# A change to a kernel

A Trainium2 kernel in raw Bass. Each change is traced through the code before it is run; then its result is given, and at the end why.

## The inputs

From the reference program:

~~~python
D_MODEL = 2048
BATCH = 1
SEQ = 256
DEPTH = 1
DEC_BATCH = 1
DEC_SEQ = 64
PAST_LEN = 256
CHUNK = 64
Q_BLOCK = 128
ATT_HEADS = 8
ATT_HD = 64
ATT_WIDTH = ATT_HEADS * 2 * ATT_HD
ROPE_DIM = ATT_HD // 4
ROPE_THETA = 500000.0
SSM_WIDTH = D_MODEL - ATT_WIDTH
SSM_P = 16
SSM_GROUPS = SSM_WIDTH // SSM_P
SSM_N = 64
DT_MIN = 0.001
DT_MAX = 0.1
IN_WIDTH = 3 * ATT_WIDTH + SSM_WIDTH
PEER_HEADS = 8
PEER_KEYS = 128
PEER_EXPERTS = PEER_KEYS * PEER_KEYS
PEER_QDIM = 256
PEER_HALF = PEER_QDIM // 2
PEER_TOPK = 16
PEER_BLOCK = 128
EPS = 1e-6
NEG_INF = -1e30
kernel_name = 'hymba_diffattn_s5_peer_stream_step'
~~~

The reference program's inputs, by name, type and shape:

~~~text
x_prompt: float32 [1, 256, 2048]
x_sample: float32 [1, 64, 2048]
cache_k: float32 [1, 1, 256, 8, 2, 64]
cache_v: float32 [1, 1, 256, 8, 128]
state_ssm_re: float32 [1, 1, 64, 64]
state_ssm_im: float32 [1, 1, 64, 64]
norm1_g: float32 [1, 2048]
w_in: float32 [1, 2048, 4096]
q_norm_g: float32 [1, 64]
k_norm_g: float32 [1, 64]
lambda_q1: float32 [1, 64]
lambda_k1: float32 [1, 64]
lambda_q2: float32 [1, 64]
lambda_k2: float32 [1, 64]
subln_g: float32 [1, 128]
ssm_a_re: float32 [1, 64, 64]
ssm_a_im: float32 [1, 64, 64]
ssm_log_dt: float32 [1, 64]
ssm_b_re: float32 [1, 64, 64, 16]
ssm_b_im: float32 [1, 64, 64, 16]
ssm_c_re: float32 [1, 64, 16, 64]
ssm_c_im: float32 [1, 64, 16, 64]
ssm_d: float32 [1, 1024]
w_glu: float32 [1, 1024, 1024]
b_glu: float32 [1, 1024]
w_out: float32 [1, 2048, 2048]
norm2_g: float32 [1, 2048]
w_peer_q: float32 [1, 2048, 2048]
peer_keys: float32 [1, 8, 2, 128, 128]
peer_u: float32 [1, 16384, 2048]
peer_v: float32 [1, 16384, 2048]
~~~

## The kernel

This version passes the check below. Parts that the changes do not touch are left out, as marked.

~~~python
import math
import numpy as np
import concourse.bass as bass
from concourse import mybir
from contextlib import ExitStack
F32 = mybir.dt.float32
F32R = mybir.dt.float32r
BF16 = mybir.dt.bfloat16
U32 = mybir.dt.uint32
I32 = mybir.dt.int32
ALU = mybir.AluOpType
ACT = mybir.ActivationFunctionType
AX = mybir.AxisListType
P = 128
D = 2048
T_PROMPT, T_SAMPLE = 256, 64
T = T_PROMPT + T_SAMPLE
TILES = [(0, 128), (128, 128), (256, 64)]
NT = len(TILES)
DC = D // P
COLS = 512
BLOCK = 2048
HEADS, HD = 8, 64
PAST = 256
SSM_W, SSM_P, GROUPS, SSM_N = 1024, 16, 64, 64
GP = GROUPS // 2
# ... lines 27 to 32 stand in the diff
LAM_INIT = 0.8 - 0.6 * math.exp(-0.3 * 0)
SLOTS = 4
SECTIONS = 4
SEC = PK // SECTIONS
TOK = T // SEC
LOW = -3.0e38
# ... lines 39 to 45 left out
def build(nc, io):
    ctx = ExitStack()
    def sb(name, shape, dt=F32):
        return ctx.enter_context(nc.sbuf_tensor(name, shape, dt))
    def sem(name):
        return ctx.enter_context(nc.semaphore(name))
    with ctx:
        ARENA = 43590
        ring = sb("ring", [P, SLOTS, BLOCK])
        ident = sb("ident", [P, P])
# ... lines 56 to 59 left out
        with ExitStack() as front:
            xT = front.enter_context(nc.sbuf_tensor("xT", [P, DC, T], F32))[:, :, :]
        with ExitStack() as front:
            front.enter_context(nc.sbuf_tensor("arena_before_xn2T", [P, 12288], F32))
            xn2T = front.enter_context(nc.sbuf_tensor("xn2T", [P, DC, T], F32))[:, :, :]
            front.enter_context(nc.sbuf_tensor("arena_before_gates", [P, 23184 - 17408], F32))
# ... lines 66 to 70 left out
        psum = ctx.enter_context(nc.psum_tensor("psum", [P, 8, COLS], F32))
# ... lines 72 to 78 left out
        def at(word, *dims):
            n = math.prod(dims)
            assert word + n <= ARENA, (word, dims)
            r = arena[:, word:word + n]
            if len(dims) == 2:
                return r.rearrange("p (a b) -> p a b", a=dims[0])
            if len(dims) == 3:
                return r.rearrange("p (a b c) -> p a b c", a=dims[0], b=dims[1])
            return r
        def spread(ap, *shape):
            return ap.broadcast_to(list(shape))
# ... lines 90 to 93 left out
        h0 = stat(2 * GP)
        skip = stat(GROUPS)
        lam_in = stat(4, HD)
        ssq, var, rstd = stat(NT), stat(NT), stat(NT)
# ... lines 98 to 104 left out
        WX = [at(17408, GP, 128), at(21504, GP, 128)]
        tmp_big = at(0, GP, 128)
        bbar = [at(4096, 512), at(4608, 512)]
        PWR, PWI = at(14336, 9, GP), at(14624, 9, GP)
        prm = at(14912, 3, GP)
        sm_ = [at(15008 + 32 * i, GP) for i in range(11)]
        smi = at(15008 + 32 * 11, GP)
        bcin = at(25600, 4, 512)
        nci = at(27648, 512)
        AJR, AJI = at(28160, 8, GP), at(28416, 8, GP)
        CA = [at(29696, GP, 128), at(25600, GP, 128)]
        tmp_ca = [at(33792, GP, 128), at(37888, GP, 128)]
        k7 = at(42016, 1024)
        Tm = at(33792, STEP, 1024)
        mask = at(43040, 2, 256)
        dmask = at(43552, 16)
        qkT = at(0, 16, T)
        ckT, cv = at(5120, HEADS, PAST), at(7168, 2, 1024)
        sm = at(9216, 2, 2, T)
        wT = at(10496, 2, 3, 128)
        o_tok = at(11264, NT, 1024)
        sq_head = at(5120, 2048)
# ... lines 127 to 141 stand in the diff
        bglu = at(20480, 1024)
        x2 = at(0, NT, D)
        xn2 = at(6144, NT, D)
        qT = at(17408, HC, T)
        keys = at(22528, D)
        sc = at(10240, NT, D)
# ... lines 148 to 170 left out
        gpart = ex(28320, 480, BF16).rearrange("p (a b) -> p a b", a=3)
        gsum = ex(28800, TOK * SEC)
        x3 = ex(0, NT * D).rearrange("p (a b) -> p a b", a=NT)
        def a_block(s):
            return B_EXP + 2 * SEC * s
        def b_block(s, half):
# ... lines 177 to 183 stand in the diff
            ovar ostd o_ready x_in xs ug_tr ug wt_tr wt f_mm f_out hp hc h_out y_mm y_gl y_save y_in
            yT_tr y_hi y_lo glu_mm glu_b glu_s s_ready mix_tr mix_hi mix_lo x_re out_mm out_x bg
            ssq2 var2 std2 xn2 tr2 xn2T keys x_hi pq_mm qT sc_mm sc_out gmx gex picks pick_tr pickT
            x_lo w_hi w_lo w_used one eq gs_mm gs_out h_g e_w g_lo g_hi e_o e_acc x_sv x_bk fin_tr fin y_out dve act pool rec""".split()
        S = {n: sem(n) for n in names}
        class Chain:
            def __init__(self, eng, name):
                self.eng, self.sem, self.n = eng, S[name], 0
            def add(self, ins):
                self.n += 1
                ins.then_inc(self.sem, 1)
            def wait(self):
                self.eng.wait_ge(self.sem, self.n)
            def __call__(self, ins):
                self.add(ins)
                self.wait()
        block = ctx.enter_context(nc.Block())
        CONSTS = [(ident[:, :], io["ident"]), (g1, io["norm1_g"]), (g2, io["norm2_g"]),
                  (iota, io["iota"].partition_broadcast(P)), (rope, io["rope"]), (qk_g[:, 0, :], io["q_g"].partition_broadcast(P)),
                  (qk_g[:, 1, :], io["k_g"].partition_broadcast(P)), (sub_g, io["sub_g"].partition_broadcast(P)),
                  (h0[:, 0:GP], io["h0_re"]), (h0[:, GP:], io["h0_im"]), (dmask, io["dmask"]),
                  (skip, io["skip"])] + [
                      (lam_in[:, i, :], io[n].partition_broadcast(P)) for i, n in enumerate(("lq1", "lq2", "lk1", "lk2"))]
        S5IN = [(prm[:, 0, :], io["a_re"]), (prm[:, 1, :], io["a_im"]), (prm[:, 2, :], io["log_dt"])] + [
            (bcin[:, i, :], io[n]) for i, n in enumerate(("b_re", "b_im", "c_re", "c_im"))]
        ALL_CONSTS = 16 * len(CONSTS)
        @block.sync
        def _(sp):
            for n, (t0, r) in enumerate(TILES):
                sp.dma_start(x_tok[0:r, n, :], io["x"][t0:t0 + r, :]).then_inc(S[f"x{n}"], 16)
            def turn(source, first, base, i, free=True):
                for s in range(SLOTS):
                    src = io[source][bass.ds(i * SLOTS + (first + s), 1)].rearrange("o p n -> (o p) n")
                    if free:
                        sp.wait_ge(S["w_lo"], i * (4 * SLOTS) + 4 * (base + s - SLOTS + 1))
                    sp.dma_start(ring[:, s, :], src).then_inc(S[f"slot{s}"], 16)
            turn("w_in", 0, B_IN, 0, free=False)
            with sp.Fori(1, N_IN // SLOTS // 2) as i:
                turn("w_in", 0, B_IN, i)
            sp.wait_ge(S["in_out"], 2 * NT)
            for n, (t0, r) in enumerate(TILES):
                sp.dma_start(io["u_tmp"][t0:t0 + r, :], proj[0:r, 0, n, :]).then_inc(S["u_saved"], 16)
            with sp.Fori(N_IN // SLOTS // 2, N_IN // SLOTS) as i:
# ... lines 227 to 229 left out
            for n, (t0, r) in enumerate(TILES):
                sp.dma_start(io["k_all"][t0:t0 + r, :], proj[0:r, 2, n, :]).then_inc(S["k_out"], 16)
            sp.wait_ge(S["in_out"], 8 * NT)
            for n, (t0, r) in enumerate(TILES):
                sp.dma_start(io["v_all"][t0:t0 + r, :], proj[0:r, 3, n, :]).then_inc(S["v_out"], 16)
# ... lines 235 to 237 left out
            sp.dma_start(ckT, io["cache_k"]).then_inc(S["cache"], 16)
            for b in range(2):
                sp.dma_start(cv[:, b, :], io["cache_v"][b * P:(b + 1) * P, :]).then_inc(S["cache"], 16)
            sp.wait_ge(S["pv"], NT * HEADS)
            sp.wait_ge(S["v_out"], 16 * NT)
            sp.dma_start(X[0:CH, :], io["u_tmp"].rearrange("(c i) n -> c (i n)", i=STEP)).then_inc(S["xs"], 16)
            with sp.Fori(0, N_OUT // SLOTS) as i:
# ... lines 245 to 247 left out
            for n, (t0, r) in enumerate(TILES):
                sp.dma_start(io["x_tmp"][t0:t0 + r, :], x2[0:r, n, :]).then_inc(S["x_sv"], 16)
            with sp.Fori(1, N_PQ // SLOTS) as i:
                turn("w_pq", 0, B_PQ, i)
            for s in range(SECTIONS):
                with sp.Fori(0, SEC // SLOTS) as i:
                    turn("peer_u", s * SEC, a_block(s), i)
                with sp.Fori(0, SEC // SLOTS) as i:
# ... lines 256 to 258 left out
            for n, (t0, r) in enumerate(TILES):
                sp.dma_start(x3[0:r, n, :], io["x_tmp"][t0:t0 + r, :]).then_inc(S["x_bk"], 16)
            for n, (t0, r) in enumerate(TILES):
                sp.wait_ge(S["fin"], 4 * (n + 1))
                sp.dma_start(io["y"][t0:t0 + r, :], x3[0:r, n, :]).then_inc(S["y_out"], 16)
            sp.wait_ge(S["y_out"], 16 * NT)
        @block.gpsimd
        def _(pool):
            for dst, src in S5IN:
                pool.dma_start(dst, src).then_inc(S["s5in"], 16)
            def low_parts(first, end):
                with pool.Fori(first // SLOTS, end // SLOTS) as i:
# ... lines 271 to 277 left out
            pool.dma_start(mask, io["mask"]).then_inc(S["mask"], 16)
            pool.wait_ge(S["s5w"], 1)
            four = (P, GP, STEP, SSM_P)
            def cols(ap):
                return ap.rearrange("p g (j n) -> p g j n", j=STEP)
            def steps(ap):
                return spread(ap.rearrange("p j g -> p g j").unsqueeze(3), *four)
            def chans(ap):
                return spread(ap.rearrange("p (g n) -> p g n", g=GP).unsqueeze(2), *four)
            rr, ri, cre, cim, ncim = steps(AJR), steps(AJI), chans(bcin[:, 2, :]), chans(bcin[:, 3, :]), chans(nci)
            pool.tensor_tensor(cols(CA[0]), rr, cre, ALU.mult).then_inc(S["ca"], 1)
            pool.tensor_tensor(cols(tmp_ca[0]), ri, cim, ALU.mult).then_inc(S["ca"], 1)
            pool.wait_ge(S["ca"], 2)
            pool.tensor_tensor(CA[0], CA[0], tmp_ca[0], ALU.subtract).then_inc(S["ca"], 1)
            pool.tensor_tensor(cols(tmp_ca[1]), ri, cre, ALU.mult).then_inc(S["ca"], 1)
# ... lines 293 to 323 stand in the diff
            for n, (t0, r) in enumerate(TILES):
                pool.dma_start(x2[0:r, n, :], io["x"][t0:t0 + r, :]).then_inc(S["x_re"], 16)
            pool.dma_start(keys, io["keys"]).then_inc(S["keys"], 16)
            low_parts(B_GLU, B_EXP + 2 * PK)
        @block.scalar
        def _(act):
            chain = Chain(act, "act")
            for dst, src in CONSTS:
                act.dma_start(dst, src).then_inc(S["consts"], 16)
            for n, (t0, r) in enumerate(TILES):
                act.wait_ge(S[f"x{n}"], 16)
                act.activation(sq_full[0:r, :], x_tok[0:r, n, :], ACT.Square, accum_out=ssq[0:r, n:n + 1]).then_inc(S["ssq"], 1)
                act.wait_ge(S["ssq"], n + 1)
            for n, (t0, r) in enumerate(TILES):
                act.wait_ge(S["var"], n + 1)
                act.activation(var[0:r, n:n + 1], var[0:r, n:n + 1], ACT.Sqrt).then_inc(S["std"], 1)
            def high_rows(src, ready, hi_s):
                for m in range(12):
                    n, j = divmod(m, 4)
                    t0, r = TILES[n]
                    act.wait_ge(S[ready], m + 1)
                    act.activation(x_parts[:, 0, 4 * j:4 * j + 4, t0:t0 + r], src[:, 4 * j:4 * j + 4, t0:t0 + r],
                                   ACT.Copy).then_inc(S[hi_s], 1)
            def high(i, b, turn=SLOTS):
                k = b % SLOTS
                act.wait_ge(S[f"slot{k}"], i * (16 * turn // SLOTS) + 16 * (b // SLOTS + 1))
                for q in range(4):
                    if not (isinstance(i, int) and i == b == 0):
                        act.wait_ge(S["w_used"], i * (4 * turn) + (4 * b + q - 3))
                    act.activation(w_parts[:, q, 0, :], ring[:, k, 512 * q:512 * (q + 1)], ACT.Copy).then_inc(S["w_hi"], 1)
            high_rows(xT, "xT", "x1_hi")
# ... lines 355 to 364 left out
            def evac_in(i, c2):
                for n, (t0, r) in enumerate(TILES):
                    dst = proj[0:r, bass.ds(i, 1), n, c2 * COLS:(c2 + 1) * COLS].rearrange("p o n -> p (o n)")
                    act.wait_ge(S["in_mm"], i * (2 * NT) + (c2 * NT + n + 1))
                    act.activation(dst, psum[0:r, 3 * c2 + n, :], ACT.Copy).then_inc(S["in_out"], 1)
# ... lines 370 to 373 left out
            act.wait_ge(S["s5w"], 1)
            with act.Fori(1, 3) as i:
# ... lines 376 to 389 left out
                    act.wait_ge(S["hvar"], n + 1)
                    act.activation(hv[0:r, :], hv[0:r, :], ACT.Sqrt).then_inc(S["hstd"], 1)
            evac_in(3, 1)
            for n, (t0, r) in enumerate(TILES):
                for j in range(4):
                    act.wait_ge(S["qk_tr"], 4 * n + j + 1)
# ... lines 396 to 401 stand in the diff
                act.wait_ge(S["w_tr"], u + 1)
# ... lines 403 to 409 stand in the diff
            for u in range(NT * HEADS):
                n, h = divmod(u, HEADS)
                r, kk = TILES[n][1], keys_of[n]
                for c in range(2):
                    act.wait_ge(S["s_mx"], u + 1)
                    act.activation(sm[0:r, u % 2, c, 0:kk], sm[0:r, u % 2, c, 0:kk], ACT.Exp,
                                   bias=nb[0:r, u % 2, c:c + 1], scale=HD ** -0.5,
# ... lines 417 to 423 stand in the diff
            for q in range(16):
                act.wait_ge(S["wt_tr"], q + 1)
                if q >= 2:
                    act.wait_ge(S["f_mm"], q - 1)
                act.activation(WTs[:, q % 2, :], bank(6 + q % 2), ACT.Copy).then_inc(S["wt"], 1)
                if q in (2, 5, 8):
# ... lines 430 to 439 stand in the diff
                for g4 in range(4):
                    ins = act.activation(dst[:, 8 * (q // 2) + 2 * g4 + q % 2], psum[0:CH, q % 8, 128 * g4:128 * g4 + 128].rearrange("p (j n) -> p j n", j=STEP),
                                         ACT.Gelu_apprx_tanh)
                ins.then_inc(S["y_gl"], 1)
            high(0, B_GLU)
            for n, (t0, r) in enumerate(TILES):
                for j in range(2):
                    act.wait_ge(S["yT_tr"], 2 * n + j + 1)
                    act.activation(x_parts[:, 0, 4 * j:4 * j + 4, t0:t0 + r],
                                   bank(2 * n + j).rearrange("p (a b) -> p a b", a=4)[:, :, 0:r], ACT.Copy).then_inc(S["y_hi"], 1)
# ... lines 450 to 457 left out
            for n, (t0, r) in enumerate(TILES):
                for j in range(4):
                    act.wait_ge(S["mix_tr"], 4 * n + j + 1)
                    act.activation(x_parts[:, 0, 4 * j:4 * j + 4, t0:t0 + r],
                                   bank((4 * n + j) % 8).rearrange("p (a b) -> p a b", a=4)[:, :, 0:r], ACT.Copy).then_inc(S["mix_hi"], 1)
            for b in range(1, SLOTS):
                high(0, B_OUT + b)
            with act.Fori(1, N_OUT // SLOTS) as i:
# ... lines 466 to 468 left out
            for n, (t0, r) in enumerate(TILES):
                act.wait_ge(S["out_x"], 9 + n + 1)
                act.activation(xn2[0:r, n, :], x2[0:r, n, :], ACT.Square, accum_out=ssq[0:r, n:n + 1]).then_inc(S["ssq2"], 1)
                act.wait_ge(S["ssq2"], n + 1)
            for n, (t0, r) in enumerate(TILES):
                act.wait_ge(S["var2"], n + 1)
                act.activation(var[0:r, n:n + 1], var[0:r, n:n + 1], ACT.Sqrt).then_inc(S["std2"], 1)
            high_rows(xn2T, "xn2T", "x_hi")
            def queries_out(c):
                act.wait_ge(S["w_used"], 4 * B_PQ + 16 * (c + 1))
                for k in range(4):
                    act.activation(qT[:, 4 * c + k, :], bank(4 * (c % 2) + k, T), ACT.Copy).then_inc(S["qT"], 1)
            def scores_out(c):
                for n, (t0, r) in enumerate(TILES):
                    act.wait_ge(S["sc_mm"], NT * c + n + 1)
                    act.activation(sc[0:r, n, COLS * c:COLS * (c + 1)], psum[0:r, 4 * (c % 2) + n, :], ACT.Copy).then_inc(S["sc_out"], 1)
# ... lines 485 to 537 left out
        def _(dve):
            chain = Chain(dve, "dve")
            def tt(out, a, b, op):
                return dve.tensor_tensor(out, a, b, op)
            def var_of(dst, src, n):
                return dve.tensor_scalar(dst, src, 1.0 / n, EPS, ALU.mult, ALU.add)
            def norm_rows(src, dst, ssq_s, var_s, std_s, xn_s):
                for n, (t0, r) in enumerate(TILES):
                    dve.wait_ge(S[ssq_s], n + 1)
                    var_of(var[0:r, n:n + 1], ssq[0:r, n:n + 1], D).then_inc(S[var_s], 1)
                for n, (t0, r) in enumerate(TILES):
                    dve.wait_ge(S[std_s], n + 1)
                    chain(dve.reciprocal(rstd[0:r, n:n + 1], var[0:r, n:n + 1]))
                    dve.tensor_scalar(dst[0:r, n, :], src[0:r, n, :], rstd[0:r, n:n + 1], None, ALU.mult).then_inc(S[xn_s], 1)
            def gain_out(dst, gain, tr_s, out_s):
                for n, (t0, r) in enumerate(TILES):
                    for j in range(4):
                        dve.wait_ge(S[tr_s], 4 * n + j + 1)
                        tt(dst[:, 4 * j:4 * j + 4, t0:t0 + r],
                           bank((4 * n + j) % 8).rearrange("p (a b) -> p a b", a=4)[:, :, 0:r],
                           spread(gain[:, 4 * j:4 * j + 4].unsqueeze(2), P, 4, r), ALU.mult).then_inc(S[out_s], 1)
            norm_rows(x_tok, x_tok, "ssq", "var", "std", "xn")
            dve.wait_ge(S["consts"], ALL_CONSTS)
            gain_out(xT, g1, "tr1", "xT")
            def low_rows(src_of, hi_s, lo_s, quads=4):
                for m in range(quads * NT):
# ... lines 564 to 566 left out
                    part = (slice(None), slice(4 * j, 4 * j + 4), slice(t0, t0 + r))
                    tt(x_parts[:, 1][part], src_of(m, r, part), x_parts[:, 0][part].bitcast(F32), ALU.subtract).then_inc(S[lo_s], 1)
# ... lines 569 to 572 left out
            dve.tensor_reduce(lam2, lam_in[:, 0:2, :], AX.X, ALU.add).then_inc(S["lam_e"], 1)
# ... lines 574 to 577 left out
            mag, half, full = sm_[0], sm_[1], sm_[2]
# ... lines 579 to 588 left out
            dve.tensor_scalar(half, ang, 0.5, None, ALU.mult).then_inc(S["s5dt"], 1)
# ... lines 590 to 610 left out
            def times(outr, outi, ar, ai, br, bi, tmp):
                chain(tt(outr, ar, br, ALU.mult))
                chain(tt(tmp, ai, bi, ALU.mult))
                chain(tt(outr, outr, tmp, ALU.subtract))
                chain(tt(outi, ar, bi, ALU.mult))
                chain(tt(tmp, ai, br, ALU.mult))
                chain(tt(outi, outi, tmp, ALU.add))
            for k in (1, 2, 4):
                shape = (P, k, GP)
                by = (spread(AJR[:, k - 1:k, :], *shape), spread(AJI[:, k - 1:k, :], *shape))
# ... lines 621 to 645 left out
            a8r, a8n = a8[:, 0:64], a8[:, 64:128]
# ... lines 647 to 650 left out
            dve.sem_inc(S["s5w"], 1)
            dve.wait_ge(S["in_out"], 6 * NT)
            dve.wait_ge(S["u_saved"], 16 * NT)
            for n, (t0, r) in enumerate(TILES):
# ... lines 655 to 666 left out
                half = (r, 2, 16, 8)
# ... lines 668 to 674 left out
                chain(tt(b, m[2], m[3], ALU.add))
                dve.sem_inc(S["qk_ready"], 1)
            keys_of = [128, 256, 320]
            def head_out(u):
                n, h = divmod(u, HEADS)
                r = TILES[n][1]
                dve.wait_ge(S["pv"], u + 1)
                dve.tensor_copy(o_tok[0:r, n, 128 * h:128 * h + 128], psum[0:r, 6 + u % 2, 0:128]).then_inc(S["o_out"], 1)
            dve.wait_ge(S["mask"], 16)
            dve.wait_ge(S["k_out"], 16 * NT)
            units = NT * HEADS
            for u in range(units + 3):
                scores, weights = u < units, 1 <= u <= units
                if scores:
                    n = u // HEADS
                    r, kk, b = TILES[n][1], keys_of[n], u % 2
                    dst, src = sm[0:r, b, :, 0:kk], psum[0:r, 2 * b:2 * b + 2, 0:kk]
# ... lines 692 to 694 left out
                    if n < 2:
                        tt(dst, src, spread(mask[0:r, n:n + 1, 0:kk], r, 2, kk), ALU.add).then_inc(S["s_sm"], 1)
                    else:
                        dve.tensor_copy(dst, src).then_inc(S["s_sm"], 1)
                if u >= 3:
                    head_out(u - 3)
                if weights:
                    wn = (u - 1) // HEADS
                    wr, wk, wb = TILES[wn][1], keys_of[wn], (u - 1) % 2
                    e0, e1 = sm[0:wr, wb, 0, 0:wk], sm[0:wr, wb, 1, 0:wk]
                if scores:
                    dve.wait_ge(S["s_sm"], u + 1)
                    chain.add(dve.tensor_reduce(mx[0:r, b, :], dst, AX.X, ALU.max))
                if weights:
                    dve.wait_ge(S["s_exp"], 2 * u)
                    chain.add(dve.reciprocal(rz[0:wr, wb, :], z[0:wr, wb, :]))
# ... lines 711 to 713 left out
                if weights:
                    chain.add(tt(rz[0:wr, wb, 1:2], rz[0:wr, wb, 1:2], nlam[0:wr], ALU.mult))
                    chain.add(dve.tensor_scalar(e0, e0, rz[0:wr, wb, 0:1], None, ALU.mult))
                    chain.wait()
                    dve.scalar_tensor_tensor(e0, e1, rz[0:wr, wb, 1:2], e0, ALU.mult, ALU.add).then_inc(S["w_ready"], 1)
            dve.wait_ge(S["o_out"], units)
            dve.wait_ge(S["xs"], 16)
            Xv = X[0:CH, :].rearrange("p (i g n) -> p g i n", i=STEP, g=GROUPS)
            for k in range(8):
# ... lines 723 to 728 stand in the diff
                chain(tt(sq, o, o, ALU.mult))
                chain(dve.tensor_reduce(hs[0:r, 0:HEADS], sq, AX.X, ALU.add))
                var_of(hv[0:r, 0:HEADS], hs[0:r, 0:HEADS], 2 * HD).then_inc(S["ovar"], 1)
                dve.wait_ge(S["ostd"], n + 1)
                chain(dve.reciprocal(hr[0:r, 0:HEADS], hv[0:r, 0:HEADS]))
                chain(dve.tensor_scalar(hr[0:r, 0:HEADS], hr[0:r, 0:HEADS], 1.0 - LAM_INIT, None, ALU.mult))
                chain(tt(o, o, spread(hr[0:r, 0:HEADS].unsqueeze(2), r, HEADS, 2 * HD), ALU.mult))
                tt(o, o, spread(sub_g[0:r].unsqueeze(1), r, HEADS, 2 * HD), ALU.mult).then_inc(S["o_ready"], 1)
            dve.wait_ge(S["f_mm"], 16)
            for ri in range(2):
                for b in range(3):
                    k = min(12, GP - 12 * b)
# ... lines 741 to 767 stand in the diff
                for n, (t0, r) in enumerate(TILES):
                    dve.wait_ge(S["glu_mm"], 3 * c + n + 1)
                    cc = slice(c * COLS, (c + 1) * COLS)
                    tt(z_tok[0:r, n, cc], psum[0:r, 3 * c + n, :], bglu[0:r, cc], ALU.add).then_inc(S["glu_b"], 1)
            dve.wait_ge(S["y_in"], 16 * NT)
            dve.wait_ge(S["glu_s"], 2 * NT)
            for n, (t0, r) in enumerate(TILES):
                tt(z_tok[0:r, n, :], z_tok[0:r, n, :], y_tok[0:r, n, :], ALU.mult).then_inc(S["s_ready"], 1)
            low_rows(from_bank, "mix_hi", "mix_lo")
            dve.wait_ge(S["x_re"], 16 * NT)
            for c in range(4):
                for n, (t0, r) in enumerate(TILES):
                    dve.wait_ge(S["out_mm"], 3 * c + n + 1)
                    xx = x2[0:r, n, c * COLS:(c + 1) * COLS]
                    tt(xx, psum[0:r, 3 * (c % 2) + n, :], xx, ALU.add).then_inc(S["out_x"], 1)
            norm_rows(x2, xn2, "ssq2", "var2", "std2", "xn2")
            gain_out(xn2T, g2, "tr2", "xn2T")
            low_rows(lambda m, r, part: xn2T[part], "x_hi", "x_lo")
            def top16(rows, values, value_of, index_of, rest_of, count):
                for k in range(count):
                    chain.add(dve.max(value_of(k)[:, 0:8], values(k)))
                chain.wait()
                for k in range(count):
                    chain.add(dve.max_index(index_of(k)[:, 0:8], value_of(k)[:, 0:8], values(k)))
                    chain.add(dve.match_replace(rest_of(k), value_of(k)[:, 0:8], values(k), LOW))
                chain.wait()
                for k in range(count):
                    chain.add(dve.max(value_of(k)[:, 8:16], rest_of(k)))
                chain.wait()
                for k in range(count):
                    chain.add(dve.max_index(index_of(k)[:, 8:16], value_of(k)[:, 8:16], rest_of(k)))
                chain.wait()
            for c in range(4):
                for n, (t0, r) in enumerate(TILES):
                    dve.wait_ge(S["sc_out"], NT * c + n + 1)
                    at_c = slice(HC * n + 4 * c, HC * n + 4 * c + 4)
# ... lines 804 to 806 left out
            for n, (t0, r) in enumerate(TILES):
# ... lines 808 to 810 left out
                chain(tt(cand[0:r].rearrange("p h (a b) -> p h a b", a=TOPK), spread(s4[:, :, 0, :].unsqueeze(3), *four),
                         spread(s4[:, :, 1, :].unsqueeze(2), *four), ALU.add))
                top16(r, lambda k: cand[0:r, k, :], lambda k: fv[0:r, k, :], lambda k: fp[0:r, k, :],
                      lambda k: cand2[0:r, k, :], PH)
                tt(gate[0:r, n, :].rearrange("p (h k) -> p h k", h=PH), fv[0:r], spread(fv[0:r, :, 0:1], r, PH, TOPK),
# ... lines 816 to 827 left out
            for n, (t0, r) in enumerate(TILES):
# ... lines 829 to 832 left out
                tt(g3, g3, spread(gs[0:r].unsqueeze(2), r, PH, TOPK), ALU.mult).then_inc(S["picks"], 1)
# ... lines 834 to 843 left out
            def one_hots(s, i, k, free=True):
# ... lines 845 to 856 left out
                tt(oneA[k % 2].rearrange("p c (t i) -> p c t i", t=TOK), spread(eqA.unsqueeze(1), P, 3, TOK, SEC),
                   spread(gpart[:, :, tok].unsqueeze(3), P, 3, TOK, SEC), ALU.mult).then_inc(S["one"], 1)
            def gates_out(s, i, k):
# ... lines 860 to 862 left out
                dve.tensor_reduce(dst, three, AX.X, ALU.add).then_inc(S["gs_out"], 1)
# ... lines 864 to 867 left out
            def parts(s, half, i, k, free=True):
# ... lines 869 to 875 left out
                if free:
                    dve.wait_ge(S["w_used"], i * 16 + (4 * b_block(s, half) + 2 * (k - 1)))
# ... lines 878 to 880 left out
            for s in range(SECTIONS):
# ... lines 882 to 894 left out
                for half in range(2):
                    if half == 0:
                        parts(s, 1, 0, 0)
                    for k in range(8):
                        if k % 4 == 3:
                            dve.wait_ge(S["w_used"], 4 * b_block(s, half) + 2 * SEC - 1 + k // 4)
                        else:
                            dve.wait_ge(S["e_o"], 6 * (2 * s + half) + k - k // 4 + 1)
                        a = acc[:, 8 * half + k, :]
                        if s == 0:
                            dve.tensor_copy(a, bank(k, T)).then_inc(S["e_acc"], 1)
                        else:
                            tt(a, bank(k, T), a, ALU.add).then_inc(S["e_acc"], 1)
# ... lines 908 to 914 left out
            for n, (t0, r) in enumerate(TILES):
                for j in range(4):
                    dve.wait_ge(S["fin_tr"], 4 * n + j + 1)
                    xx = x3[0:r, n, COLS * j:COLS * (j + 1)]
                    tt(xx, psum[0:r, (4 * n + j) % 8, :], xx, ALU.add).then_inc(S["fin"], 1)
        @block.tensor
        def _(pe):
            def transposes(src_of, ready, tr, out, quads, extra=0):
                for n, (t0, r) in enumerate(TILES):
                    pe.wait_ge(S[ready], n + 1)
                    for j in range(quads):
# ... lines 926 to 928 left out
                        for k in range(4):
                            ins = pe.transpose(psum[:, m % 8, 128 * k:128 * k + r], src_of(n, r, 4 * j + k), ident[0:r, 0:r])
                        ins.then_inc(S[tr], 1)
            def dense(i, g0, per_chunk, chunks, mm, out, first=False):
                for c in range(chunks):
                    for dc in range(4 * per_chunk):
                        q = dc % 4
                        pe.wait_ge(S["w_lo"], i * (4 * chunks * per_chunk) + (4 * (g0 + c * per_chunk) + dc + 1))
                        for n, (t0, r) in enumerate(TILES):
# ... lines 938 to 940 left out
                            o, xh, xl = psum[0:r, 3 * (c % 2) + n, :], x_parts[:, 0, dc, t0:t0 + r], x_parts[:, 1, dc, t0:t0 + r]
# ... lines 942 to 951 left out
            pe.wait_ge(S["consts"], ALL_CONSTS)
            transposes(lambda n, r, dc: x_tok[0:r, n, 128 * dc:128 * (dc + 1)], "xn", "tr1", "xT", 4)
            pe.wait_ge(S["x1_lo"], 12)
            dense(0, B_IN, 4, 2, "in_mm", "in_out", first=True)
            with pe.Fori(1, 4) as i:
# ... lines 957 to 961 left out
            def scores(u):
                n, h = divmod(u, HEADS)
# ... lines 964 to 966 left out
                if u == 2 * HEADS:
                    pe.wait_ge(S["cache"], 48)
                for c in range(2):
                    hp = slice(64 * c, 64 * c + 64)
                    q, out = qkT[hp, h, t0:t0 + r], psum[0:r, 2 * (u % 2) + c, :]
# ... lines 972 to 974 left out
                        pe.matmul(out[:, 0:PAST], q, ckT[hp, h, :], start=True, stop=True)
                        ins = pe.matmul(out[:, PAST:kk], q, qkT[hp, 8 + h, t0:t0 + r], start=True, stop=True)
                ins.then_inc(S["s_mm"], 1)
            def key_blocks(n):
                return [min(P, keys_of[n] - a) for a in range(0, keys_of[n], P)]
# ... lines 980 to 991 stand in the diff
                r, blocks = TILES[n][1], key_blocks(n)
                pe.wait_ge(S["wT"], u + 1)
                if n == 2:
                    pe.wait_ge(S["wT_part"], h + 1)
                if u >= 2:
                    pe.wait_ge(S["o_out"], u - 1)
                for k, w in enumerate(blocks):
                    if n < 2:
                        v = proj[0:w, 3, k, 128 * h:128 * h + 128]
                    else:
                        v = cv[0:w, k, 128 * h:128 * h + 128] if k < 2 else proj[0:w, 3, 2, 128 * h:128 * h + 128]
# ... lines 1003 to 1008 stand in the diff
                if u < units:
                    weights_T(u)
                if u + 2 < units:
# ... lines 1012 to 1018 stand in the diff
                    ins = pe.transpose(psum[:, k, CH * j:CH * (j + 1)], Xg[0:CH, k % 2, 128 * j:128 * (j + 1)], ident[0:CH, 0:CH])
                ins.then_inc(S["ug_tr"], 1)
            pe.wait_ge(S["ug"], 8)
            def state_matrices(q):
                if q >= 2:
                    pe.wait_ge(S["wt"], q - 1)
                for k in range(4):
                    ins = pe.transpose(psum[:, 6 + q % 2, 128 * k:128 * k + 128], WX[k % 2][:, 2 * q + k // 2, :], ident[:, :])
                ins.then_inc(S["wt_tr"], 1)
            def state_inputs(q):
                pe.wait_ge(S["wt"], q + 1)
                for k in range(8):
                    gp, ri, par = 2 * q + k // 4, (k // 2) % 2, k % 2
                    ins = pe.matmul(psum[64 * par:64 * par + 64, 3 * ri + gp // 12, CH * (gp % 12):CH * (gp % 12) + CH],
                                    WTs[:, q % 2, 128 * (2 * (k // 4) + ri) + 64 * par:128 * (2 * (k // 4) + ri) + 64 * par + 64],
                                    UG[:, 2 * gp + par, :], start=True, stop=True)
                ins.then_inc(S["f_mm"], 1)
            for q in range(17):
                if q < 16:
# ... lines 1038 to 1052 stand in the diff
            Tg = Tm.rearrange("p j (g n) -> p j g n", g=GROUPS)
            for q in range(16):
                if q >= 8:
                    pe.wait_ge(S["y_gl"], q - 7)
                for k in range(4):
                    g = 8 * (q // 2) + 2 * k + q % 2
                    pr, gp = slice(64 * (g % 2), 64 * (g % 2) + 64), g // 2
                    out = psum[0:CH, q % 8, 128 * k:128 * k + 128]
                    pe.matmul(out, UG[:, g, :], Tg[:, :, g, :], start=True, stop=False)
                    pe.matmul(out, HCt[pr, gp, :], CA[0][pr, gp, :], start=False, stop=False)
                    ins = pe.matmul(out, HCt[pr, GP + gp, :], CA[1][pr, gp, :], start=False, stop=True)
                ins.then_inc(S["y_mm"], 1)
            pe.wait_ge(S["y_gl"], 16)
            pe.wait_ge(S["y_in"], 16 * NT)
            for n, (t0, r) in enumerate(TILES):
                for j in range(2):
                    for k in range(4):
                        ins = pe.transpose(psum[:, 2 * n + j, 128 * k:128 * k + r],
                                           y_tok[0:r, n, 128 * (4 * j + k):128 * (4 * j + k + 1)], ident[0:r, 0:r])
# ... lines 1072 to 1083 left out
            def product(out, q, column, moving, start, stop):
                c = slice(column, column + 128)
# ... lines 1086 to 1088 left out
            def key_scores(c):
                pe.wait_ge(S["qT"], 4 * (c + 1))
                for n, (t0, r) in enumerate(TILES):
                    for j in range(4):
                        hc = 4 * c + j
                        ins = pe.matmul(psum[0:r, 4 * (c % 2) + n, 128 * j:128 * j + 128], qT[:, hc, t0:t0 + r],
                                        keys[:, 128 * hc:128 * (hc + 1)], start=True, stop=True)
# ... lines 1096 to 1119 left out
            for s in range(SECTIONS):
# ... lines 1121 to 1158 left out
                for half in range(2):
                    def experts_out(i, first=False, last=False):
                        for k in range(SLOTS):
                            for q in range(4):
                                ii = q // 2
                                if q % 2 == 0:
                                    pe.wait_ge(S["g_lo"], i * 8 + (SEC * (2 * s + half) + 2 * k + ii + 1))
                                pe.wait_ge(S["w_lo"], i * 16 + (4 * (b_block(s, half) + k) + q + 1))
                                start, stop = first and k == ii == 0, last and k == 3 and ii == 1
                                for d in range(4):
                                    dd = 4 * (q % 2) + d
                                    if start and (s or half):
                                        pe.wait_ge(S["e_acc"], 8 * (2 * s + half - 1) + dd + 1)
# ... lines 1172 to 1195 left out
def states(a):
    a = a.reshape(GP, 2, SSM_N, *a.shape[2:])
    return np.ascontiguousarray(np.moveaxis(a, 0, 2).reshape(P, GP, *a.shape[3:]).reshape(P, -1))
def kernel(**inputs):
# ... lines 1200 to 1207 left out
    for n, (t0, r) in enumerate(TILES):
        rope[:r, n, 0:8] = np.cos(ang[t0:t0 + r])
        rope[:r, n, 8:16] = np.sin(ang[t0:t0 + r])
    mask = np.zeros((P, 2, 256), np.float32)
# ... lines 1212 to 1214 left out
    dmask = np.zeros((P, SSM_P), np.float32)
    dmask[P - SSM_P:] = np.eye(SSM_P)
    skip = np.concatenate([np.zeros((P - SSM_P, GROUPS), np.float32), a["ssm_d"][0].reshape(GROUPS, SSM_P).T])
# ... lines 1218 to 1241 left out
    io = {k: nc.dram_tensor(f"in_{k}", v.shape, F32, kind="ExternalInput").ap() for k, v in arrays.items()}
    outs = {"y": (T, D), "k_all": (T, 1024), "v_all": (T, 1024), "states": (P, 2, 2 * GP)}
    for k, shape in outs.items():
        io[k] = nc.dram_tensor(f"out_{k}", shape, F32, kind="ExternalOutput").ap()
    for k, n in (("u_tmp", 1024), ("y_tmp", 1024), ("x_tmp", D)):
        io[k] = nc.dram_tensor(k, (T, n), F32, kind="Internal").ap()
# ... lines 1248 to 1254 left out
~~~

## The check

Each version is built for the chip and then run in the instruction-level simulator with its race detector on. The run must end, and the outputs must be finite and agree with the reference within bounds. A version can fail by a data race, a semaphore race, a deadlock, NaN or inf, wrong values, a read of memory that it has not written, or a refusal by the build. The simulator fills memory that was never written with NaN and refuses most reads of bytes that still belong to an earlier tile.

## Change 1, to the kernel above

~~~diff
--- before.py
+++ after.py
@@ -27,6 +27,8 @@
 STEP = 8
 CH_PROMPT, CH_SAMPLE = T_PROMPT // STEP, T_SAMPLE // STEP
 CH = CH_PROMPT + CH_SAMPLE
+SEG = CH_SAMPLE
+SEGS = CH // SEG
 PH, PK, TOPK = 8, 128, 16
 HC = 2 * PH
 EPS = 1e-6
@@ -127,15 +129,17 @@
         rt = at(7168, 4, 256)
         sq_o = at(16384, 1024)
         X = at(0, STEP * 1024)
-        cre2, nci2 = at(5376, 512), at(5888, 512)
-        dprod = at(6400, GROUPS, SSM_P)
+        dprod = at(6464, GROUPS, SSM_P)
         Xg = at(14336, 2, 1024)
         UG = at(8192, GROUPS, CH)
         FS = at(14336, CH, 2 * GP)
-        WTs = at(42016, 2, 512)
-        HP = at(0, CH + 2, 2 * GP)
-        t1, t2 = at(16896, 2, 64), at(17024, 2, 64)
-        HCt = at(2688, 2 * GP, CH)
+        WTs = at(5440, 2, 512)
+        HP = at(0, SEGS * (SEG + 1), 2 * GP).rearrange("p (s c) x -> p s c x", s=SEGS)
+        HCt = at(2880, 2 * GP, CH)
+        t1, t2 = at(7488, SEGS, 64), at(7808, SEGS, 64)
+        far1, far2 = (at(14336 + 1344 * i, 3 * 7, 64).rearrange("p (s c) x -> p s c x", s=3) for i in range(2))
+        pw_r, pw_i, pw_t = at(16384, SEG, GP), at(16640, SEG, GP), at(16896, SEG // 2, GP)
+        AR, AN = at(43040, SEG, 2 * GP), at(10752, SEG, 2 * GP)
         Y = at(17408, STEP * 1024)
         y_tok = at(25600, NT, 1024)
         z_tok = at(17408, NT, 1024)
@@ -177,7 +181,7 @@
             return a_block(s) + SEC + half * SEC // 2
         def bank(b, n=COLS):
             return psum[:, b, 0:n]
-        names = """consts x0 x1 x2 ssq var std rst xn tr1 xT x1_hi x1_lo mask ca c2
+        names = """consts x0 x1 x2 ssq var std rst xn tr1 xT x1_hi x1_lo mask ca dk
             slot0 slot1 slot2 slot3 in_mm in_out u_saved s5in
             lam_e lam s5dt s5exp s5sin s5w k7mm k7out k7st tz v_out k_out
             hvar hstd qk_ready qk_tr qkT  xg cache s_mm s_sm s_mx s_exp w_ready w_tr wT wT_part pv o_out
@@ -293,31 +297,35 @@
             pool.wait_ge(S["ca"], 3)
             pool.tensor_tensor(cols(tmp_ca[0]), rr, ncim, ALU.mult).then_inc(S["ca"], 1)
             pool.wait_ge(S["ca"], 5)
-            pool.wait_ge(S["xg"], 8)
-            pool.tensor_copy(cre2, bcin[:, 2, :]).then_inc(S["c2"], 1)
-            pool.tensor_copy(nci2, nci).then_inc(S["c2"], 1)
-            pool.tensor_tensor(dprod, spread(skip.unsqueeze(2), P, GROUPS, SSM_P), spread(dmask.unsqueeze(1), P, GROUPS, SSM_P),
-                               ALU.mult).then_inc(S["c2"], 1)
-            pool.wait_ge(S["c2"], 2)
+            pool.wait_ge(S["k7mm"], 2)
             pool.tensor_tensor(CA[1], tmp_ca[0], tmp_ca[1], ALU.subtract).then_inc(S["ca"], 1)
             pool.wait_ge(S["ca"], 6)
             pool.memset(Tm, 0.0).then_inc(S["tz"], 1)
             pool.wait_ge(S["tz"], 1)
             pool.wait_ge(S["k7out"], 2)
-            pool.wait_ge(S["c2"], 3)
-            pool.tensor_tensor(k7, k7, dprod.rearrange("p g n -> p (g n)"), ALU.add).then_inc(S["c2"], 1)
-            pool.wait_ge(S["c2"], 4)
+            pool.wait_ge(S["xg"], 8)
+            pool.tensor_tensor(dprod, spread(skip.unsqueeze(2), P, GROUPS, SSM_P), spread(dmask.unsqueeze(1), P, GROUPS, SSM_P),
+                               ALU.mult).then_inc(S["dk"], 1)
+            pool.wait_ge(S["dk"], 1)
+            pool.tensor_tensor(k7, k7, dprod.rearrange("p g n -> p (g n)"), ALU.add).then_inc(S["dk"], 1)
+            pool.wait_ge(S["dk"], 2)
             for j in range(STEP):
                 n = SSM_P * (j + 1)
                 pool.dma_start(Tm[0:n, j, :], k7[P - n:P, :]).then_inc(S["k7st"], 16)
             pool.wait_ge(S["hp"], 1)
-            pool.dma_start(io["states"][:, 0, :], HP[:, CH_PROMPT, :]).then_inc(S["h_out"], 16)
-            pool.dma_start(io["states"][:, 1, :], HP[:, CH + 1, :]).then_inc(S["h_out"], 16)
-            pool.wait_ge(S["y_gl"], 16)
-            pool.dma_start(io["y_tmp"].rearrange("(c i) n -> c (i n)", i=STEP), Y[0:CH, :]).then_inc(S["y_save"], 16)
-            pool.wait_ge(S["y_save"], 16)
-            for n, (t0, r) in enumerate(TILES):
-                pool.dma_start(y_tok[0:r, n, :], io["y_tmp"][t0:t0 + r, :]).then_inc(S["y_in"], 16)
+            pool.dma_start(io["states"][:, 0, :], HP[:, SEGS - 2, SEG, :]).then_inc(S["h_out"], 16)
+            pool.dma_start(io["states"][:, 1, :], HP[:, SEGS - 1, SEG, :]).then_inc(S["h_out"], 16)
+            for half in range(2):
+                cc = slice(512 * half, 512 * (half + 1))
+                pool.wait_ge(S["y_gl"], 8 * (half + 1))
+                pool.dma_start(io["y_tmp"].rearrange("(c i) n -> c i n", i=STEP)[:, :, cc],
+                               Y[0:CH, :].rearrange("p (i n) -> p i n", i=STEP)[:, :, cc]).then_inc(S["y_save"], 16)
+                if half:
+                    pool.wait_ge(S["y_mm"], 16)
+                pool.wait_ge(S["y_save"], 16 * (half + 1))
+                if half:
+                    for n, (t0, r) in enumerate(TILES):
+                        pool.dma_start(y_tok[0:r, n, :], io["y_tmp"][t0:t0 + r, :]).then_inc(S["y_in"], 16)
             pool.dma_start(bglu, io["b_glu"].partition_broadcast(P)).then_inc(S["bg"], 16)
             pool.wait_ge(S["h_out"], 32)
             pool.wait_ge(S["y_mm"], 16)
@@ -396,6 +404,10 @@
                     act.activation(qkT[:, 4 * j:4 * j + 4, t0:t0 + r],
                                    bank((4 * n + j) % 8).rearrange("p (a b) -> p a b", a=4)[:, :, 0:r], ACT.Copy).then_inc(S["qkT"], 1)
             keys_of = [128, 256, 320]
+            def products_out(parity):
+                act.wait_ge(S["k7mm"], parity + 1)
+                act.activation(k7.rearrange("p (g c n) -> p c g n", c=2, n=SSM_P)[:, parity],
+                               bank(5).rearrange("p (g n) -> p g n", g=GP), ACT.Copy).then_inc(S["k7out"], 1)
             def weights_T(u):
                 n, h = divmod(u, HEADS)
                 r, kk = TILES[n][1], keys_of[n]
@@ -403,7 +415,7 @@
                 if u >= 2:
                     act.wait_ge(S["pv"], u - 1)
                 full = kk // P
-                src = bank(4 + u % 2).rearrange("p (a b) -> p a b", a=4)
+                src = bank(4).rearrange("p (a b) -> p a b", a=4)
                 act.activation(wT[:, u % 2, 0:full, 0:r], src[:, 0:full, 0:r], ACT.Copy).then_inc(S["wT"], 1)
                 if kk % P:
                     act.activation(wT[0:64, u % 2, full, 0:r], src[0:64, full, 0:r], ACT.Copy).then_inc(S["wT_part"], 1)
@@ -417,7 +429,10 @@
                                    accum_out=z[0:r, u % 2, c:c + 1]).then_inc(S["s_exp"], 1)
                 if u:
                     weights_T(u - 1)
+                if u == 12:
+                    products_out(0)
             weights_T(NT * HEADS - 1)
+            products_out(1)
             for k in range(8):
                 act.wait_ge(S["ug_tr"], k + 1)
                 act.activation(UG[:, 8 * k:8 * k + 8, :], bank(k, 320).rearrange("p (a b) -> p a b", a=8), ACT.Copy).then_inc(S["ug"], 1)
@@ -430,10 +445,6 @@
                     n, r = q // 3, TILES[q // 3][1]
                     act.wait_ge(S["ovar"], n + 1)
                     act.activation(hv[0:r, 0:HEADS], hv[0:r, 0:HEADS], ACT.Sqrt).then_inc(S["ostd"], 1)
-            for b in range(2):
-                act.wait_ge(S["k7mm"], b + 1)
-                act.activation(k7.rearrange("p (g c n) -> p c g n", c=2, n=SSM_P)[:, b],
-                               bank(6 + b).rearrange("p (g n) -> p g n", g=GP), ACT.Copy).then_inc(S["k7out"], 1)
             for q in range(16):
                 act.wait_ge(S["y_mm"], q + 1)
                 dst = Y[0:CH, :].rearrange("p (j g n) -> p g j n", j=STEP, g=GROUPS)
@@ -723,6 +734,15 @@
                 if k >= 2:
                     dve.wait_ge(S["ug_tr"], k - 1)
                 dve.tensor_copy(Xg[0:CH, k % 2, :].rearrange("p (g i n) -> p g i n", g=8, i=STEP), Xv[:, 8 * k:8 * k + 8]).then_inc(S["xg"], 1)
+            chain(dve.tensor_copy(pw_r[:, 0, :], a8r[:, 0:GP]))
+            chain(dve.tensor_copy(pw_i[:, 0, :], a8n[:, GP:]))
+            for k in (1, 2, 4):
+                by = (spread(pw_r[:, k - 1:k, :], P, k, GP), spread(pw_i[:, k - 1:k, :], P, k, GP))
+                times(pw_r[:, k:2 * k, :], pw_i[:, k:2 * k, :], pw_r[:, 0:k, :], pw_i[:, 0:k, :], *by, pw_t[:, 0:k, :])
+            chain.add(dve.tensor_copy(AR[:, :, 0:GP], pw_r))
+            chain.add(dve.tensor_copy(AR[:, :, GP:], pw_r))
+            chain.add(dve.tensor_scalar(AN[:, :, 0:GP], pw_i, -1.0, None, ALU.mult))
+            chain(dve.tensor_copy(AN[:, :, GP:], pw_i))
             for n, (t0, r) in enumerate(TILES):
                 o = o_tok[0:r, n, :].rearrange("p (h d) -> p h d", h=HEADS)
                 sq = sq_o[0:r, :].rearrange("p (h d) -> p h d", h=HEADS)
@@ -741,27 +761,38 @@
                     chain(dve.tensor_copy(FS[:, :, 32 * ri + 12 * b:32 * ri + 12 * b + k].rearrange("p c g -> p g c"),
                                           bank(3 * ri + b, 40 * k).rearrange("p (g c) -> p g c", g=k)))
             dve.sem_inc(S["f_out"], 1)
-            chain(dve.memset(HP[:, 0, :], 0.0))
-            chain(dve.tensor_copy(HP[:, CH_PROMPT + 1, :], h0))
-            def chunk(i, old, new, add, k):
-                a8rs, u1, u2 = spread(a8r.unsqueeze(1), P, k, 64), t1[:, 0:k, :], t2[:, 0:k, :]
-                tt(u1, old, a8rs, ALU.mult).then_inc(S["rec"], 1)
-                tt(u2[:, :, 0:GP], old[:, :, GP:], spread(a8n[:, 0:GP].unsqueeze(1), P, k, GP), ALU.mult).then_inc(S["rec"], 1)
-                tt(u2[:, :, GP:], old[:, :, 0:GP], spread(a8n[:, GP:].unsqueeze(1), P, k, GP), ALU.mult).then_inc(S["rec"], 1)
+            chain.add(dve.memset(HP[:, 0:SEGS - 1, 0, :], 0.0))
+            chain(dve.tensor_copy(HP[:, SEGS - 1, 0, :], h0))
+            with dve.Fori(0, SEG) as i:
+                def slot(k):
+                    return HP[:, :, bass.ds(i + k, 1), :].rearrange("p s o x -> p s (o x)")
+                old = slot(0)
+                add = FS.rearrange("p (s c) x -> p s c x", s=SEGS)[:, :, bass.ds(i, 1), :].rearrange("p s o x -> p s (o x)")
+                tt(t1, old, spread(a8r.unsqueeze(1), P, SEGS, 2 * GP), ALU.mult).then_inc(S["rec"], 1)
+                tt(t2[:, :, 0:GP], old[:, :, GP:], spread(a8n[:, 0:GP].unsqueeze(1), P, SEGS, GP), ALU.mult).then_inc(S["rec"], 1)
+                tt(t2[:, :, GP:], old[:, :, 0:GP], spread(a8n[:, GP:].unsqueeze(1), P, SEGS, GP), ALU.mult).then_inc(S["rec"], 1)
                 dve.wait_ge(S["rec"], i * 5 + 3)
-                tt(u1, u1, u2, ALU.add).then_inc(S["rec"], 1)
+                tt(t1, t1, t2, ALU.add).then_inc(S["rec"], 1)
                 dve.wait_ge(S["rec"], i * 5 + 4)
-                tt(new, u1, add, ALU.add).then_inc(S["rec"], 1)
+                tt(slot(1), t1, add, ALU.add).then_inc(S["rec"], 1)
                 dve.wait_ge(S["rec"], i * 5 + 5)
-            off = CH_PROMPT + 1
-            for i in range(CH_SAMPLE):
-                chunk(i, HP[:, i:i + off + 1:off, :], HP[:, i + 1:i + off + 2:off, :],
-                      FS[:, i:i + CH_PROMPT + 1:CH_PROMPT, :], 2)
-            with dve.Fori(CH_SAMPLE, CH_PROMPT) as i:
-                chunk(i, HP[:, bass.ds(i, 1), :], HP[:, bass.ds(i + 1, 1), :], FS[:, bass.ds(i, 1), :], 1)
+            dve.wait_ge(S["rec"], 5 * SEG)
+            def carried(new, add, old, ar, an, u1, u2):
+                chain.add(tt(u1, old, ar, ALU.mult))
+                chain.add(tt(u2[..., 0:GP], old[..., GP:], an[..., 0:GP], ALU.mult))
+                chain(tt(u2[..., GP:], old[..., 0:GP], an[..., GP:], ALU.mult))
+                chain(tt(u1, u1, u2, ALU.add))
+                chain(tt(new, u1, add, ALU.add))
+            chain(dve.tensor_copy(HP[:, 1, 0, :], HP[:, 0, SEG, :]))
+            for g in (1, 2, 3):
+                carried(HP[:, g + 1, 0, :] if g < 3 else HP[:, g, SEG, :], HP[:, g, SEG, :], HP[:, g, 0, :],
+                        AR[:, SEG - 1, :], AN[:, SEG - 1, :], t1[:, 0, :], t2[:, 0, :])
             dve.sem_inc(S["hp"], 1)
-            dve.tensor_copy(HCt[:, :, 0:CH_PROMPT], HP[:, 0:CH_PROMPT, :].rearrange("p c x -> p x c")).then_inc(S["hc"], 1)
-            dve.tensor_copy(HCt[:, :, CH_PROMPT:], HP[:, off:off + CH_SAMPLE, :].rearrange("p c x -> p x c")).then_inc(S["hc"], 1)
+            inner = (P, 3, SEG - 1, 2 * GP)
+            carried(HP[:, 1:4, 1:SEG, :], HP[:, 1:4, 1:SEG, :], spread(HP[:, 1:4, 0:1, :], *inner),
+                    spread(AR[:, 0:SEG - 1, :].unsqueeze(1), *inner), spread(AN[:, 0:SEG - 1, :].unsqueeze(1), *inner), far1, far2)
+            dve.tensor_copy(HCt.rearrange("p x (s c) -> p x s c", s=SEGS),
+                            HP[:, :, 0:SEG, :].rearrange("p s c x -> p x s c")).then_inc(S["hc"], 1)
             low_rows(from_bank, "y_hi", "y_lo", 2)
             dve.wait_ge(S["bg"], 16)
             for c in range(2):
@@ -980,12 +1011,12 @@
             def weights_T(u):
                 n, r, b = u // HEADS, TILES[u // HEADS][1], u % 2
                 pe.wait_ge(S["w_ready"], u + 1)
-                if u >= 2:
-                    pe.wait_ge(S["wT"], u - 1)
-                if u >= 2 * HEADS + 2:
-                    pe.wait_ge(S["wT_part"], u - 2 * HEADS - 1)
+                if u:
+                    pe.wait_ge(S["wT"], u)
+                if u > 2 * HEADS:
+                    pe.wait_ge(S["wT_part"], u - 2 * HEADS)
                 for k, w in enumerate(key_blocks(n)):
-                    ins = pe.transpose(psum[0:w, 4 + b, 128 * k:128 * k + r], sm[0:r, b, 0, 128 * k:128 * k + w], ident[0:r, 0:r])
+                    ins = pe.transpose(psum[0:w, 4, 128 * k:128 * k + r], sm[0:r, b, 0, 128 * k:128 * k + w], ident[0:r, 0:r])
                 ins.then_inc(S["w_tr"], 1)
             def values(u):
                 (n, h), b = divmod(u, HEADS), u % 2
@@ -1003,6 +1034,18 @@
                     ins = pe.matmul(psum[0:r, 6 + b, 0:128], wT[0:w, b, k, 0:r], v, start=k == 0, stop=k == len(blocks) - 1)
                 ins.then_inc(S["pv"], 1)
             units = NT * HEADS
+            def s5_products(u):
+                parity, part = divmod(u, units // 2)
+                pr = slice(64 * parity, 64 * parity + 64)
+                if u == units // 2:
+                    pe.wait_ge(S["k7out"], 1)
+                for gp in range(3 * part, min(3 * part + 3, GP)):
+                    out = psum[:, 5, 16 * gp:16 * gp + 16]
+                    pe.matmul(out, WX[0][pr, gp, :], bcin[pr, 2, 16 * gp:16 * gp + 16], start=True, stop=False)
+                    ins = pe.matmul(out, WX[1][pr, gp, :], nci[pr, 16 * gp:16 * gp + 16], start=False, stop=True)
+                    if gp == GP - 1:
+                        ins.then_inc(S["k7mm"], 1)
+            pe.wait_ge(S["s5w"], 1)
             scores(0)
             scores(1)
             for u in range(units + 1):
@@ -1012,7 +1055,10 @@
                     scores(u + 2)
                 if u:
                     values(u - 1)
+                if u < units:
+                    s5_products(u)
             pe.wait_ge(S["o_out"], units)
+            pe.wait_ge(S["k7out"], 2)
             for k in range(8):
                 pe.wait_ge(S["xg"], k + 1)
                 for j in range(8):
@@ -1038,15 +1084,7 @@
                     state_matrices(q)
                 if q:
                     state_inputs(q - 1)
-            pe.wait_ge(S["c2"], 2)
-            for b in range(2):
-                pr = slice(64 * b, 64 * b + 64)
-                for gp in range(GP):
-                    out = psum[:, 6 + b, 16 * gp:16 * gp + 16]
-                    pe.matmul(out, WX[0][pr, gp, :], cre2[pr, 16 * gp:16 * gp + 16], start=True, stop=False)
-                    ins = pe.matmul(out, WX[1][pr, gp, :], nci2[pr, 16 * gp:16 * gp + 16], start=False, stop=True)
-                ins.then_inc(S["k7mm"], 1)
-            pe.wait_ge(S["hc"], 2)
+            pe.wait_ge(S["hc"], 1)
             pe.wait_ge(S["ca"], 6)
             pe.wait_ge(S["f_out"], 1)
             pe.wait_ge(S["k7st"], 16 * STEP)
~~~

### Trace

1. The diff in order.
   - Constants: SEG = 8 and SEGS = 40/8 = 5.
   - Arena: `cre2`/`nci2` are dropped. `dprod`, `WTs`, `HP`, `HCt`, `t1`, `t2` move, and `far1/2`, `pw_*`, `AR`, `AN` are new.
   - Names: `c2` becomes `dk`.
   - Pool: CA[1] now waits `k7mm` 2; `dprod` moves; the state DMAs use new indices; Y is saved in two halves.
   - Act: `products_out` evacuates bank 5 into `k7`; `weights_T` reads bank 4 only.
   - DVE: power table, five-segment recurrence, carry, one `hc`.
   - PE: one weight bank, `s5_products` inside the attention loop, new waits.

2. Arena words.
   - `HP` 45·64 = 0..2880; `HCt` 2880..5440; `WTs` 5440..6464; `dprod` 6464..7488; `t1` 7488..7808; `t2` 7808..8128; `UG` 8192..10752; `AN` 10752..11264; `o_tok` from 11264.
   - `FS` 14336..16896; `far1/2` 14336..17024; `pw_r` 16384, `pw_i` 16640, `pw_t` 16896..17024; `AR` 43040..43552, where `dmask` starts.
   - Tables live together do not overlap. The aliases to test are X (0..8192), `wT` (10496..11264), mask (43040..43552), `FS`/`far`, and `sq_o` (16384..17408).

3. Is X dead before its reuse?
   - `dprod` follows Pool's `wait_ge(S["xg"], 8)`.
   - `WTs` is written after `wt_tr`. Its transposes follow `ug` 8, hence `ug_tr` 8, hence `xg` 8.
   - `HP`, `t1`, `t2` are written after DVE's `f_mm` 16, which lies beyond the same chain. All close.

4. `AN` over `wT`: DVE waits `o_out` 24, which follows `pv` 24, the last read of `wT`. `AR` over mask: the last mask add belongs to u = 15, and DVE waits `s_sm` for each unit. `pw_*` versus `sq_o`: the four table copies end in a `chain(...)` that waits for all of them before `sq` is written. `FS` then overwrites `pw_*`, but only `AR`/`AN` are read later. `far` overwrites `FS` after `wait_ge(S["rec"], 5 * SEG)`.

5. Power table. Slot 0 is A8, with `a8n[:, GP:]` the positive imaginary part, since it multiplies old real into new imaginary. k=1 gives slot 1 = power 2; k=2 gives slots 2,3 = slots 0,1 times power 2; k=4 gives slots 4..7 from power 4. `pw_t` holds 4 rows, enough for k=4. Slot j is power j+1. `AN`'s first half is −im, matching `a8n`. Every `times` operation waits on its chain, as needed: the Trainium skill's Vector page says a same-engine read-after-write needs a semaphore.

6. Recurrence. Starts: segments 0..3 zero, segment 4 `h0`; a chain wait ends both writes.
   - Trip 0 reads HP slot 0 and FS chunks 0, 8, 16, 24, 32, writes slot 1, with waits 3, 4, 5.
   - Trip 4 reads slot 4, waits 23, 24, 25.
   - Trip 7 reads slot 7, writes slot 8, ends at 40.
   - `t1` is reused only after the previous trip's fifth increment. FS index 8s+i stays within 39.

7. Carry. HP[1,0] = HP[0,8]. g=1 writes HP[2,0] = HP[1,8] + A⁸·HP[1,0]; g=2 writes HP[3,0]; g=3 writes HP[3,8], the prompt's final state. `AR[SEG-1]` is the eighth power of the chunk step: correct. Inner slots 1..7 of segments 1..3 then add powers 1..7 times the segment start. Segment 0 and the sample segment need nothing. Does this disturb the state DMAs? They read slot 8 of segments 3 and 4; inner writes stop at slot 7.

8. Operand shapes. Inner operands are [P,3,7,64], three free dims; the half views are [P,3,7,32], also three. The kernel's own `(P, 3, TOK, SEC)` products have that rank. The HCt copy has input strides x 1, s 576, c 64: three free dims. Its count covers 64·40 elements. `u2[..., 0:GP]` uses an ellipsis; whether the access-pattern class takes it is not shown by any printed line. The meaning is plain for numpy-like indexing, so this stays a small open point.

9. Bank 4, now single. PE `weights_T(u)` waits `wT` ≥ u, the evacuation of u−1. At u=17 it also waits `wT_part` ≥ 1, unit 16's tail; at u=23, ≥ 7. Does this cycle? Act copies unit u−1 after exp(u). Exp(u) needs scores(u), issued by PE at trip u−2. The copy needs `w_tr` u (PE trip u−1) and `pv` u−2 (values(u−3), PE trip u−2). All lie before PE's wait at trip u, so no cycle.

10. Products, bank 5. At u=0 gp 0..2, at u=5 gp 15..17, at u=10 gp 30..31 with `k7mm` 1, at u=11 an empty range. At u=12 PE waits `k7out` 1, then repeats on partitions 64..127; `k7mm` 2 comes at u=22. Act's `products_out(0)` follows exp(12) and weights_T(11). Those need scores(12) (PE trip 10) and `w_tr` 12 (trip 11): no cycle. The Trainium skill's PSUM page says a start clears bits across the bank, not data. Each 16-column pair finishes before the next start, so sums survive. The `k7out` wait also keeps the two row groups from writing this bank together.

11. Did the earlier transposes in banks 4 and 5 drain? Before the first product PE passes `w_ready` 1, which needs Act's first exponentials, after all twelve qkT copies on Act's strict FIFO. After attention PE waits `k7out` 2 before the ug transposes reuse bank 5.

12. Inputs of the products: PE waits `s5w`, after DVE's setup of WX and nci; Pool reads bcin and nci on the same semaphore. CA[1] occupies 25600..29696, over bcin and nci, so an early write would destroy them. Pool's `wait_ge(S["k7mm"], 2)` closes this. It may now run before attention ends. The owner of 28672..29696 then, if any, is in left-out lines; Tm covers only words where tmp_ca was already written.

13. k7 at 42016 no longer shares with WTs. Pool adds `dprod` after `k7out` 2 and `dk` 1, and stores after `dk` 2. Removed with `c2`: the PE wait and both copies; no printed `c2` use remains. `hc` now reaches 1 and PE waits 1.

14. Y halves. q 0..7 covers g 0..31, columns 0..511 at every step. `y_gl` 8 releases that half while Act writes only columns 512..1023. `y_save` is waited at 16 and 32, never with two transfers outstanding. `y_tok` at 25600 overlies CA[1]; Pool waits `y_mm` 16 first. `bglu` over Y comes after `y_save` 32.

15. Do the queues meet after attention? Act waits `ug_tr` after products_out(1); PE waits `k7out` 2, supplied already. Pool's Tm stores need `k7out` 2 and `xg` 8, both independent of Pool. PE's y stage needs `hc`, `ca` 6 and `k7st` 128, all issued before Pool waits on `y_gl`. Act's `ovar` waits follow the DVE power work, which needs nothing from Act past `products_out(1)`. No cycle.

16. Weighing: no fault was met. The riskiest access is CA[1] over bcin/nci, closed by `pool.wait_ge(S["k7mm"], 2)`. What remains is the ellipsis and unseen arena tenants. The forecast is a pass.

Verdict before the run: it passes the check (chance of passing: 80 in 100).

### Result

The version passed the check.

## Why change 1 passed

A near version failed with a data race:

~~~text
PsumBankConflict: PSUM bank conflict (core 0): PE WRITE(psum) and the earlier Activation READ(psum) both use PSUM bank 5, partitions 0-31, and nothing orders them: the earlier instruction is Activation instruction #288 and engine PE is only synchronized with Activation instructions through #287.
Prior Instruction I-1566 : ACT Activation wait:S[k7mm]>=2 out=[dt.float32@arena_set+42032:[[43590, 128], [32, 32], [1, 16]]] in=[dt.float32@psum_set+2560:[[4096, 128], [1, 512]], 0, 1, 0] func=ActivationFunctionType.Copy  update:S[k7out]++1
[cut]
~~~

From that version to this one:

~~~diff
--- before.py
+++ after.py
@@ -1059,4 +1059,5 @@
                     s5_products(u)
             pe.wait_ge(S["o_out"], units)
+            pe.wait_ge(S["k7out"], 2)
             for k in range(8):
                 pe.wait_ge(S["xg"], k + 1)
~~~

The place where the near version broke is the last evacuation of bank 5. The second parity of `s5_products` ends at u = 22, and only after `weights_T(NT * HEADS - 1)` does Activation run `products_out(1)`, which reads all of bank 5 into `k7`. PE meanwhile leaves attention through the copies of unit 23 and `o_out`, neither of which depends on that read. It then starts the UG transposes into `psum[:, k, ...]`, where k = 5 is bank 5.

`pe.wait_ge(S["k7out"], 2)` holds PE until that read has finished. The near version lacks only this line. Its message names the Activation read at psum offset 2560 = 5·512, waiting `S[k7mm]>=2`, updating `S[k7out]`, with output at 42032 = 42016 + 16: `products_out(1)`. PE was ordered only through Activation #287; the read is #288. The PE writer is cut from the message; it is likely the k = 5 transposes.

The rule comes from the message and the Trainium skill's PSUM page: two engines must not use one bank and quadrant unordered, and the hardware does not arbitrate. The first parity is guarded by `pe.wait_ge(S["k7out"], 1)`; removing that wait is not run.

The trace in hindsight. Step 11 decided it: "After attention PE waits `k7out` 2 before the ug transposes reuse bank 5". Step 16 instead ranked CA[1] over bcin/nci as riskiest; its wait on `k7mm` 2 is a real guard, but dropping it is not run.

A false statement is in step 15: "both independent of Pool". `k7out` 2 and `xg` 8 lie behind attention, where DVE waits `mask` 16, a load Pool itself issues. Pool issues it earlier in its stream, so there is still no cycle. The same step says that `hc`, `ca` 6 and `k7st` 128 are "all issued before Pool waits on `y_gl`"; `hc` is DVE's, comes after `hp`, and Pool does not wait for it, but it needs nothing that Pool issues later. Two smaller slips do not touch the verdict: in step 1 `HP` does not move, since it still starts at word 0 and only grows, and in step 4 `FS` ends at 16896, so it overwrites `pw_r` and `pw_i` but not `pw_t`.

The pass settles the ellipsis doubt of step 8 for the build, and for this simulator run the left-out owner of 28672..29696 in step 12.

To carry over. When work moved into an earlier phase takes over a PSUM bank, check that the next phase's first writer of that bank is ordered after its last evacuation (here by the wait on `k7out` 2), not merely after the older phase's end.
